# A change to a kernel

A Trainium2 kernel in Tile. Each change is traced through the code before it is run; then its result is given, and at the end why.

## The inputs

From the reference program:

~~~python
D_MODEL = 1024
BATCH = 1
SEQ = 256
DEPTH = 2
GRID_W = 64
CTX_LEN = 256
BRANCH_W = 512
N_BRANCH = 3
ML_HEADS = 4
ML_DH = 128
ML_W = ML_HEADS * ML_DH
ML_CHUNK = 64
ML_CONV = 3
DF_HEADS = 4
DF_DQK = 64
DF_DV = 128
DF_W = DF_HEADS * DF_DV
DF_QBLOCK = 128
ROPE_BASE = 10000.0
NA_HEADS = 8
NA_DH = 64
NA_W = NA_HEADS * NA_DH
NA_KH = 8
NA_KW = 16
NA_KBW = 2 * NA_KW
D_FF = 2816
EPS = 1e-6
IN_SIZES = (ML_W, ML_W, ML_W, ML_W, 4 * ML_HEADS,
            2 * DF_HEADS * DF_DQK, 2 * DF_HEADS * DF_DQK, DF_W,
            NA_W, NA_W, NA_W,
            N_BRANCH * D_MODEL)
D_IN = sum(IN_SIZES)
kernel_name = "hybrid_mlstm_diffattn_natten_macaron_dit"
_drawn_inputs = setup_inputs
def setup_inputs(seed: int = 0) -> dict:
    key = jax.random.key(seed)
    ks = jax.random.split(key, 24)
    D = D_MODEL
    def nrm(k, shape, s):
        return jax.random.normal(k, shape, jnp.float32) * s
    ib = nrm(ks[12], (DEPTH, 2, 1, ML_HEADS), 0.1)
    fb = 3.0 + 3.0 * jax.random.uniform(ks[13], (DEPTH, 2, 1, ML_HEADS), jnp.float32)
    return {
        'x': nrm(ks[0], (BATCH, SEQ, D), 1.0),
        'c': nrm(ks[1], (BATCH, D), 1.0),
        'ctx': nrm(ks[2], (BATCH, CTX_LEN, D), 1.0),
        'c_ctx': nrm(ks[3], (D,), 1.0),
        'w_ada': nrm(ks[4], (DEPTH, D, 9 * D), D ** -0.5),
        'b_ada': nrm(ks[5], (DEPTH, 9 * D), 0.02),
        'norm_g': 1.0 + nrm(ks[6], (DEPTH, 3, D), 0.05),
        'ffn_w1': nrm(ks[7], (DEPTH, 2, D, 2 * D_FF), D ** -0.5),
        'ffn_w2': nrm(ks[8], (DEPTH, 2, D_FF, D), D_FF ** -0.5),
        'w_in': nrm(ks[9], (DEPTH, D, D_IN), D ** -0.5),
        'ml_conv_w': nrm(ks[10], (DEPTH, ML_CONV, 2 * ML_W), ML_CONV ** -0.5),
        'ml_conv_b': nrm(ks[11], (DEPTH, 2 * ML_W), 0.02),
        'ml_gate_b': jnp.concatenate([ib, fb], axis=2).reshape(DEPTH, 4 * ML_HEADS),
        'ml_norm_g': 1.0 + nrm(ks[14], (DEPTH, ML_W), 0.05),
        'df_lambda': nrm(ks[15], (DEPTH, 4, DF_DQK), 0.1),
        'df_norm_g': 1.0 + nrm(ks[16], (DEPTH, DF_W), 0.05),
        'na_rel_bias': nrm(ks[17], (DEPTH, NA_HEADS, 2 * NA_KH - 1, 2 * NA_KW - 1), 0.1),
        'w_branch': nrm(ks[18], (DEPTH, N_BRANCH, BRANCH_W, D), BRANCH_W ** -0.5),
        'w_out': nrm(ks[19], (DEPTH, D, D), D ** -0.5),
        'final_g': 1.0 + nrm(ks[20], (D,), 0.05),
    }
def setup_inputs(seed=0):
    import zlib
    import numpy as np
    out = dict(_drawn_inputs(seed))
    spreads = {}
    factors = {'ml_conv_b': 8.0,
     'ml_norm_g': 4.601,
     'df_lambda': 8.0,
     'df_norm_g': 3.489,
     'na_rel_bias': 8.0}
    for name, (base, spread) in spreads.items():
        noise = np.random.default_rng([zlib.crc32(name.encode()), seed]).standard_normal(out[name].shape)
        drawn = base * np.exp(spread * noise) if base else spread * noise
        out[name] = __import__('jax').numpy.asarray(drawn.astype(out[name].dtype))
    for name, factor in factors.items():
        out[name] = (out[name] * factor).astype(out[name].dtype)
    return out
~~~

## The kernel

This version passes the check below.

~~~python
import math
from contextlib import ExitStack
import numpy as np
import concourse.bass as bass
import concourse.tile as tile
from concourse import mybir
from concourse._compat import with_exitstack
F32 = mybir.dt.float32
F32R = mybir.dt.float32r
AF = mybir.ActivationFunctionType
ALU = mybir.AluOpType
AX = mybir.AxisListType
P = 128
D = 1024
KC = D // P
L = 2
FF = 2816
NF = FF // P
NCTX = 256
NLAT = 256
T = NCTX + NLAT
NT = T // P
EPS = 1e-6
HML = 4
HDF = 4
HNA = 8
SLICES = (slice(0, NCTX), slice(NCTX, T))
W2CUT = (0, 8, 15, 22)
TILE_G = 52
MASKED = -1.0e30
class Beside:
    def __init__(self):
        self.now = []
    def add(self, gen, steps, ticks):
        self.now.append([gen, steps / max(ticks, 1), 0.0])
    def tick(self):
        for e in list(self.now):
            e[2] += e[1]
            while e[2] >= 1.0:
                e[2] -= 1.0
                if next(e[0], "end") == "end":
                    self.now.remove(e)
                    break
    def drain(self, gen=None):
        for e in list(self.now):
            if gen is None or e[0] is gen:
                for _ in e[0]:
                    pass
                self.now.remove(e)
@with_exitstack
def tile_backbone(ctx: ExitStack, tc: tile.TileContext, I, out: bass.AP):
    nc = tc.nc
    mm = nc.tensor.matmul
    ctx.enter_context(tc.manual_schedule(engines={mybir.EngineType.PE}))
    cp = ctx.enter_context(tc.tile_pool(name="cp", bufs=1))
    wp = ctx.enter_context(tc.tile_pool(name="wp", bufs=3))
    hp = ctx.enter_context(tc.tile_pool(name="hp", bufs=1))
    np_ = ctx.enter_context(tc.tile_pool(name="np", bufs=2))
    ps = ctx.enter_context(tc.tile_pool(name="ps", bufs=8, space=bass.MemoryType.PSUM))
    beside = Beside()
    tick = beside.tick
    def psum():
        return ps.tile([P, 512], F32, tag="p", name="p")
    def const(name, shape, eng=None):
        t = cp.tile(shape, F32, name="c_" + name)
        (eng or nc.scalar).dma_start(out=t, in_=I[name])
        return t
    cT = const("cT", [P, KC, 2])
    b_ada = const("b_ada", [P, L, 9, KC])
    norm_g = const("norm_g", [P, L, 3, KC])
    ident = const("ident", [P, P])
    x = cp.tile([P, KC, T], F32, name="x")
    for dt in range(KC):
        nc.scalar.dma_start(out=x[:, dt, :], in_=I["xT"][:, dt, :])
    final_g = const("final_g", [P, KC])
    ones = cp.tile([P, P], F32, name="ones")
    nc.gpsimd.memset(ones, 1.0)
    half = cp.tile([P, 8], F32, name="half")
    nc.gpsimd.memset(half, -0.5)
    modT = [cp.tile([P, 9, 2, KC], F32, name=f"modT{l}") for l in range(L)]
    amod = [cp.tile([P, 3, 2, KC], F32, name=f"amod{l}") for l in range(L)]
    gmod = [cp.tile([P, 3, 2, KC], F32, name=f"gmod{l}") for l in range(L)]
    sc = cp.tile([P, KC, 32], F32, name="sc")
    nc.gpsimd.memset(sc, 0.0)
    th = cp.tile([P, KC, 2], F32, name="cth")
    nc.scalar.activation(th, cT, AF.Tanh, scale=0.5)
    nc.vector.scalar_tensor_tensor(th, th, 1.0, cT, ALU.add, ALU.mult)
    nc.vector.tensor_scalar_mul(sc[:, :, 0:2], th, 0.5)
    def ada(l, mods):
        for mod in mods:
            pa = psum()
            for kc in range(KC):
                raw = wp.tile([P, 1024], F32, tag="raw", name="raw", bufs=4)
                nc.sync.dma_start(out=raw, in_=I["w_ada"][l, kc * P:(kc + 1) * P, mod * D:(mod + 1) * D])
                for j in range(4):
                    mm(pa[32 * j:32 * j + 32, 0:256], sc[:, kc, :], raw[:, j * 256:(j + 1) * 256],
                       start=kc == 0, stop=kc == KC - 1)
                yield
            rows = np_.tile([P, 256], F32, tag="rows", name="rows", bufs=1)
            nc.scalar.copy(rows, pa[:, 0:256])
            yield
            pt = psum()
            for q in range(2):
                nc.tensor.transpose(pt[:, q * P:(q + 1) * P], rows[:, q * P:(q + 1) * P], ident)
            v = pt[:, 0:256].rearrange("p (q j c) -> p j q c", q=2, j=4)
            for cls in range(2):
                nc.vector.tensor_tensor(
                    modT[l][:, mod, cls, :].rearrange("p (j q) -> p j q", j=4), v[:, :, :, cls],
                    b_ada[:, l, mod, :].rearrange("p (j q) -> p j q", j=4), ALU.add)
            which, what = divmod(mod, 3)
            if what == 1:
                for cls in range(2):
                    nc.vector.scalar_tensor_tensor(amod[l][:, which, cls, :], modT[l][:, mod, cls, :], 1.0,
                                                   norm_g[:, l, which, :], ALU.add, ALU.mult)
            elif what == 2:
                nc.vector.tensor_scalar_mul(gmod[l][:, which], modT[l][:, mod], 0.5 if which == 1 else 0.25)
    def split(hi, lo, src):
        nc.scalar.copy(hi, src)
        nc.vector.tensor_sub(lo, src, hi.bitcast(F32))
    def weights(src, n=1024, extra=None):
        raw = wp.tile([P, 1024], F32, tag="raw", name="raw", bufs=4)
        nc.sync.dma_start(out=raw[:, :n], in_=src)
        hi = (extra or wp).tile([P, 1024], F32R, tag="whi", name="whi")
        lo = (extra or wp).tile([P, 1024], F32R, tag="wlo", name="wlo")
        split(hi[:, :n], lo[:, :n], raw[:, :n])
        return hi, lo
    def three(dst, w, wat, a, aat, start, stop):
        mm(dst, w[0][:, wat], a[1][:, aat[0], aat[1]], start=start, stop=False)
        mm(dst, w[0][:, wat], a[0][:, aat[0], aat[1]], start=False, stop=False)
        mm(dst, w[1][:, wat], a[0][:, aat[0], aat[1]], start=False, stop=stop)
    def dense(pt, w, k0, a, at, first, last, n=KC):
        for k in range(n):
            three(pt[:, at], w, slice(k * P, (k + 1) * P), a, (k0 + k, at), first and k == 0, last and k == n - 1)
            tick()
    def split_pair(name):
        return (hp.tile([P, KC, T], F32R, tag="hhi", name="hhi"),
                hp.tile([P, KC, T], F32R, tag="hlo", name="hlo"))
    ssq = cp.tile([P, T], F32, name="ssq")
    def square_sum(dt, cs):
        if dt == 0:
            nc.scalar.activation(ssq[:, cs], x[:, dt, cs], AF.Square)
            return
        sq = np_.tile([P, 256], F32, tag="sq", name="sq", bufs=2)
        nc.scalar.activation(sq, x[:, dt, cs], AF.Square)
        nc.vector.tensor_tensor(ssq[:, cs], ssq[:, cs], sq, ALU.add)
    def rstd_rows(cs):
        n = (cs.stop - cs.start) // P
        p1 = psum()
        for t in range(n):
            mm(p1[:, t:t + 1], ssq[:, cs.start + t * P:cs.start + (t + 1) * P], ones[:, 0:1], start=True, stop=True)
        r = np_.tile([P, 4], F32, tag="r", name="r")
        nc.vector.tensor_scalar(r[:, :n], p1[:, :n], 1.0 / D, EPS, ALU.mult, ALU.add)
        nc.gpsimd.tensor_tensor(r[:, :n], r[:, :n], half[:, :n], ALU.pow)
        dg = np_.tile([P, 2, P], F32, tag="dg", name="dg", bufs=1)
        yield
        p2 = psum()
        for t in range(n):
            nc.vector.tensor_scalar_mul(dg[:, t, :], ident, r[:, t:t + 1])
            mm(p2[:, t * P:(t + 1) * P], ones, dg[:, t, :], start=True, stop=True)
        yield p2
    def norm_mod(l, which, h, cls):
        cs = SLICES[cls]
        rows = rstd_rows(cs)
        yield next(rows)
        rb = next(rows)
        for kc in range(KC):
            u = np_.tile([P, 256], F32, tag="u", name="u")
            shift = modT[l][:, 3 * which, cls, kc:kc + 1]
            nc.vector.scalar_tensor_tensor(u, x[:, kc, cs], amod[l][:, which, cls, kc:kc + 1], rb[:, 0:256],
                                           ALU.mult, ALU.mult)
            nc.scalar.activation(h[0][:, kc, cs], u, AF.Identity, bias=shift)
            nc.vector.scalar_tensor_tensor(h[1][:, kc, cs], u, shift, h[0][:, kc, cs].bitcast(F32),
                                           ALU.add, ALU.subtract)
        yield
    def residual(l, which, dt, pt, cls, nxt):
        cs = SLICES[cls]
        nc.vector.scalar_tensor_tensor(x[:, dt, cs], pt[:, cs], gmod[l][:, which, cls, dt:dt + 1],
                                       x[:, dt, cs], ALU.mult, ALU.add)
        if nxt:
            square_sum(dt, cs)
    def norm_begin(l, which, h, before):
        g = norm_mod(l, which, h, 0)
        if before:
            before(0)
        next(g)
        if before:
            before(1)
        next(g)
        if before:
            before(2)
        for _ in g:
            pass
        return norm_mod(l, which, h, 1)
    stack = {}
    def open_pool(name):
        e = stack["pool"] = ExitStack()
        return e.enter_context(tc.tile_pool(name=name, bufs=1, reuse_waits="tile"))
    def close_pool():
        stack.pop("pool").close()
    def ffn(l, i, classes, out_classes_next, before=None):
        which = 2 * i
        cs = slice(SLICES[classes[0]].start, SLICES[classes[-1]].stop)
        both = len(classes) == 2
        h = split_pair("h")
        w1 = I["w1"][l, i]
        w2 = I["w2"][l, i]
        gen = None
        if both:
            gen = norm_begin(l, which, h, before)
        else:
            for _ in norm_mod(l, which, h, classes[0]):
                pass
        pool = open_pool(f"ff{l}{i}")
        ghi = pool.tile([P, NF, T], F32R, name="ghi")
        glo = pool.tile([P, NF, T], F32R, name="glo")
        def act(j, pa, pb):
            g = pool.tile([P, T], F32, tag="g", name="g", bufs=1)[:, cs]
            nc.scalar.activation(g, pa[:, cs], AF.Tanh, scale=0.5)
            nc.vector.scalar_tensor_tensor(g, g, 1.0, pa[:, cs], ALU.add, ALU.mult)
            nc.vector.tensor_tensor(g, g, pb[:, cs], ALU.mult)
            split(ghi[:, j, cs], glo[:, j, cs], g)
        def w1_unit(k, extra=None):
            return weights(w1[k], extra=extra)
        if both:
            ws = [w1_unit(k, pool if k == 3 else None) for k in range(4)]
            pts = [psum() for _ in range(4)]
            for cls in (0, 1):
                at = SLICES[cls]
                for k in (0, 2):
                    for kc in range(KC):
                        for n in (k, k + 1):
                            three(pts[n][:, at], ws[n], slice(kc * P, (kc + 1) * P), h, (kc, at), kc == 0, kc == KC - 1)
                            tick()
                        if cls == 0 and k == 2 and kc == 3:
                            next(gen)
                    if cls == 0 and k == 0:
                        next(gen)
                    if cls == 1:
                        act(k // 2, pts[k], pts[k + 1])
        for j in range(2 if both else 0, NF):
            pts = []
            for k in (2 * j, 2 * j + 1):
                w = w1_unit(k)
                pts.append(psum())
                dense(pts[-1], w, 0, h, cs, True, True)
            act(j, *pts)
        g = (ghi, glo)
        cuts = list(zip(W2CUT, W2CUT[1:]))
        def unit(dt, u, extra=None):
            a, b = cuts[u]
            return weights(w2[dt][:, a * P:b * P], (b - a) * P, extra)
        def run(pt, w, u, at):
            a, b = cuts[u]
            dense(pt, w, a, g, at, a == 0, b == NF, b - a)
        def whole(dt):
            pt = psum()
            for u in range(len(cuts)):
                run(pt, unit(dt, u), u, cs)
            for cls in classes:
                residual(l, which, dt, pt, cls, cls in out_classes_next)
        if not both:
            for dt in range(KC):
                whole(dt)
            close_pool()
            return None
        for dt in range(KC - 2):
            whole(dt)
        p6, p6t, p7 = psum(), psum(), psum()
        for u in range(2):
            w = unit(6, u)
            run(p6, w, u, SLICES[0])
            run(p6t, w, u, SLICES[1])
        w6 = unit(6, 2, pool)
        c, t = SLICES
        run(p6, w6, 2, c)
        residual(l, which, 6, p6, 0, 0 in out_classes_next)
        w7 = [unit(7, u) for u in range(3)]
        for u in range(3):
            run(p7, w7[u], u, c)
        residual(l, which, 7, p7, 0, 0 in out_classes_next)
        def end(k):
            if k == 0:
                run(p6t, w6, 2, t)
                residual(l, which, 6, p6t, 1, 1 in out_classes_next)
            elif k == 1:
                run(p7, w7[0], 0, t)
                run(p7, w7[1], 1, t)
            else:
                run(p7, w7[2], 2, t)
                residual(l, which, 7, p7, 1, 1 in out_classes_next)
                close_pool()
        return end
    def mixers(l, before):
        full = l < L - 1
        c0 = 0 if full else NCTX
        qc = slice(c0, T)
        nq = T - c0
        qts = range(c0 // P, NT)
        lam_init = 0.8 - 0.6 * math.exp(-0.3 * l)
        allc = slice(0, T)
        wf = I["wf"][l]
        wv = I["wv"][l]
        h = split_pair("h")
        gen = norm_begin(l, 1, h, before)
        mp = open_pool(f"mx{l}")
        def small(shape, tag, bufs=2):
            return mp.tile(shape, F32, tag=tag, name=tag, bufs=bufs)
        def t2k(name):
            return mp.tile([P, T], F32, tag="t2k", name=name, bufs=17)
        def loaded(name, shape, src):
            t = mp.tile(shape, F32, name=name)
            nc.scalar.dma_start(out=t, in_=src)
            return t
        gb = loaded("gb", [P, 1], I["gate_b"][:, l:l + 1])
        cw = loaded("cw", [P, 2 * HML, 3], I["conv_w"][l])
        cb = loaded("cb", [P, 2 * HML], I["conv_b"][l])
        mg = loaded("mg", [P, 4], I["ml_g"][l])
        dfg = loaded("dfg", [P, 4], I["df_g"][l])
        def proj(tile_i, cs):
            w = weights(wf[tile_i])
            pt = psum()
            dense(pt, w, 0, h, cs, True, True)
            return pt
        def v_part(pts, w, u, ts):
            for k2 in range(2):
                kc = 2 * u + k2
                wat = slice(k2 * 512, (k2 + 1) * 512)
                for t in ts:
                    at = slice(t * P, (t + 1) * P)
                    mm(pts[t], h[0][:, kc, at], w[1][:, wat], start=kc == 0, stop=False)
                    mm(pts[t], h[0][:, kc, at], w[0][:, wat], start=False, stop=False)
                    mm(pts[t], h[1][:, kc, at], w[0][:, wat], start=False, stop=kc == KC - 1)
                    tick()
        def proj_v(vi):
            pts = [psum() for _ in range(NT)]
            for u in range(4):
                v_part(pts, weights(wv[vi, u]), u, range(NT))
            return pts
        def v_tile(name, ones_too=False):
            v = mp.tile([P, NT, HML, 132], F32, tag="v", name=name, bufs=2)
            if ones_too:
                nc.gpsimd.memset(v[:, :, :, 128:132], 1.0)
            return v
        def pow_rstd(ss, n):
            nc.vector.tensor_scalar(ss, ss, 1.0 / n, EPS, ALU.mult, ALU.add)
            nc.gpsimd.tensor_tensor(ss, ss, half[:, 0:4], ALU.pow)
        def transposed(tiles):
            pt = psum()
            for k, a in enumerate(tiles):
                nc.tensor.transpose(pt[:, k * P:(k + 1) * P], a, ident)
            return pt
        def spread(products, aux=None, steps=1, ticks=1):
            if aux:
                beside.add(aux, steps, ticks)
            for f in products:
                f()
            if aux:
                beside.drain(aux)
        ysum = mp.tile([P, KC, T], F32, name="ysum")
        def gate(i, dt, tag="tg"):
            pg = proj(28 + i * KC + dt, qc)
            t = t2k("tg2") if tag == "t2k" else mp.tile([P, T], F32, tag="tg", name="tg", bufs=2)
            nc.scalar.activation(t[:, qc], pg[:, qc], AF.Tanh, scale=0.5)
            return t
        def branch(i, d2, oT, tgs, y=None):
            w = weights(I["wb"][l, i, d2])
            for k2 in range(2):
                dt = 2 * d2 + k2
                tg = tgs[k2]
                pt = psum()
                for k in range(4):
                    three(pt[:, qc], w, slice((4 * k2 + k) * P, (4 * k2 + k + 1) * P), oT, (k, qc), k == 0, k == 3)
                    tick()
                if i == 0:
                    nc.vector.scalar_tensor_tensor(ysum[:, dt, qc], tg[:, qc], 1.0, pt[:, qc], ALU.add, ALU.mult)
                else:
                    nc.vector.scalar_tensor_tensor(tg[:, qc], tg[:, qc], 1.0, pt[:, qc], ALU.add, ALU.mult)
                    nc.vector.tensor_tensor(ysum[:, dt, qc], ysum[:, dt, qc], tg[:, qc], ALU.add)
                if y:
                    split(y[0][:, dt, qc], y[1][:, dt, qc], ysum[:, dt, qc])
        def merge(i, d2, oT):
            branch(i, d2, oT[0], [gate(i, 2 * d2 + k2) for k2 in range(2)])
        def out_pair():
            return (mp.tile([P, 4, T], F32R, tag="ohi", name="ohi", bufs=1),
                    mp.tile([P, 4, T], F32R, tag="olo", name="olo", bufs=1))
        v1 = v_tile("v1", True)
        pv1 = [psum() for _ in range(NT)]
        pg = psum()
        wv0, wv1 = weights(wv[0, 0]), weights(wv[0, 1])
        wg = weights(wf[TILE_G])
        v_part(pv1, wv0, 0, (0, 1))
        v_part(pv1, wv1, 1, (0, 1))
        next(gen)
        dense(pg, wg, 0, h, SLICES[0], True, True)
        next(gen)
        dense(pg, wg, 0, h, SLICES[1], True, True)
        z = t2k("z")
        nc.vector.tensor_scalar_add(z, pg, gb)
        v_part(pv1, wv0, 0, (2, 3))
        v_part(pv1, wv1, 1, (2, 3))
        for u in (2, 3):
            v_part(pv1, weights(wv[0, u]), u, range(NT))
        for t, pt in enumerate(pv1):
            nc.scalar.copy(v1[:, t, :, 0:128], pt.rearrange("p (h e) -> p h e", h=HML))
        e = t2k("e")
        nc.scalar.activation(e[0:64], z[0:64], AF.Abs)
        nc.scalar.activation(e[0:64], e[0:64], AF.Exp, scale=-1.0)
        nc.scalar.activation(e[0:64], e[0:64], AF.Ln, bias=1.0)
        lf = t2k("lf")
        nc.vector.scalar_tensor_tensor(lf[0:64], z[0:64], 0.0, e[0:64], ALU.min, ALU.subtract)
        def rev(a):
            return a.rearrange("p (s t) -> p s t", s=2)[:, :, ::-1]
        def fwd(a):
            return a.rearrange("p (s t) -> p s t", s=2)
        s0, si = t2k("s0"), t2k("si")
        nc.vector.tensor_copy(s0[0:32], lf[0:32])
        nc.vector.tensor_copy(fwd(s0[32:64]), rev(lf[32:64]))
        nc.vector.tensor_copy(si[0:32], z[64:96])
        nc.vector.tensor_copy(fwd(si[32:64]), rev(z[96:128]))
        def scan(a, op):
            b = t2k("scan")
            d = 1
            while d < T:
                nc.vector.tensor_copy(b[0:64, 0:d], a[0:64, 0:d])
                nc.vector.tensor_tensor(b[0:64, d:T], a[0:64, d:T], a[0:64, 0:T - d], op)
                a, b = b, (a if d > 1 else t2k("scan2"))
                d *= 2
            return a
        bc = scan(s0, ALU.add)
        gs = t2k("gs")
        nc.vector.tensor_sub(gs[0:64], si[0:64], bc[0:64])
        cm = scan(gs, ALU.max)
        ms = t2k("ms")
        nc.vector.tensor_scalar_max(ms[0:64], cm[0:64], 0.0)
        zt = t2k("zt")
        mt = mp.tile([64, T], F32, name="mt")
        nc.vector.tensor_copy(zt[0:32], gs[0:32])
        nc.vector.tensor_copy(fwd(zt[32:64]), rev(gs[32:64]))
        nc.vector.tensor_copy(mt[0:32], ms[0:32])
        nc.vector.tensor_copy(fwd(mt[32:64]), rev(ms[32:64]))
        nc.vector.tensor_tensor(zt[64:96], bc[0:32], ms[0:32], ALU.add)
        nc.vector.tensor_tensor(fwd(zt[96:128]), rev(bc[32:64]), rev(ms[32:64]), ALU.add)
        ztT = mp.tile([P, NT, 4, HML], F32, name="ztT")
        em = mp.tile([P, NT, 2, HML], F32, name="em")
        def gates_done():
            pz = transposed([zt[:, t * P:(t + 1) * P] for t in range(NT)])
            nc.vector.tensor_copy(ztT, pz.rearrange("p (t g c) -> p t g c", t=NT, g=4)[:, :, :, 0:HML])
            nc.scalar.activation(em, ztT[:, :, 2:4, :], AF.Exp, scale=-1.0)
        nc.vector.tensor_scalar_mul(mg, mg, 0.5)
        nc.vector.tensor_scalar_mul(dfg, dfg, 1.0 - lam_init)
        def conv_silu(pt, ti, cs):
            nseg = (cs.stop - cs.start) // 256
            src = pt[:, cs].rearrange("p (s t) -> p s t", s=nseg)
            y = t2k("y")
            yv = y[:, cs].rearrange("p (s t) -> p s t", s=nseg)
            nc.vector.tensor_scalar(yv, src, cw[:, ti, 1:2], cb[:, ti:ti + 1], ALU.mult, ALU.add)
            nc.vector.scalar_tensor_tensor(yv[:, :, 1:256], src[:, :, 0:255], cw[:, ti, 0:1], yv[:, :, 1:256],
                                           ALU.mult, ALU.add)
            nc.vector.scalar_tensor_tensor(yv[:, :, 0:255], src[:, :, 1:256], cw[:, ti, 2:3], yv[:, :, 0:255],
                                           ALU.mult, ALU.add)
            t = t2k("yt")
            nc.scalar.activation(t[:, cs], y[:, cs], AF.Tanh, scale=0.5)
            nc.vector.scalar_tensor_tensor(y[:, cs], t[:, cs], 1.0, y[:, cs], ALU.add, ALU.mult)
            return y
        qk = {}
        def ml_qk(hd):
            qk[hd] = (conv_silu(proj(hd, qc), hd, qc), conv_silu(proj(4 + hd, allc), 4 + hd, allc))
        reach = {}
        for a in range(NT):
            reach[0, a] = [b for b in range(NT) if b >= a and b in qts]
            reach[1, a] = [b for b in range(NT) if b in qts and
                           ((a < 2 and (b >= 2 or b <= a)) or (a >= 2 and 2 <= b <= a))]
        hs = {b: mp.tile([P, HML, P], F32, tag="hs", name="hs", bufs=4) for b in qts}
        hss = {b: mp.tile([P, 4], F32, tag="hss", name="hss", bufs=4) for b in qts}
        qscale = 0.25 * 128 ** -0.5
        def in_runs(bs):
            runs = []
            for b in bs:
                if runs and runs[-1][1] == b:
                    runs[-1][1] = b + 1
                else:
                    runs.append([b, b + 1])
            return [slice(b0 * P, b1 * P) for b0, b1 in runs]
        def ml_head(hd):
            q, k = qk.pop(hd)
            pm = []
            for dr in range(2):
                pn = psum()
                r = 32 * dr + hd
                mm(pn[:, qc], nident[0:64, r:r + 1].to_broadcast([64, P]), mt[:, qc], start=True, stop=True)
                nm = t2k("nm")
                nc.scalar.copy(nm[:, qc], pn[:, qc])
                pm.append(nm)
                yield
            pw = {}
            for a in range(NT):
                at = slice(a * P, (a + 1) * P)
                rs = slice(c0, T) if a < 2 else slice(NCTX, T)
                pS = psum()
                mm(pS[:, rs], k[:, at], q[:, rs], start=True, stop=True)
                for dr in range(2):
                    bs = reach[dr, a]
                    if not bs:
                        continue
                    w = t2k("w")
                    gcol = ztT[:, a, dr, hd:hd + 1]
                    if a in bs:
                        nc.vector.scalar_tensor_tensor(w[:, at], pm[dr][:, at], gcol, tri[:, dr, :], ALU.add, ALU.add)
                        nc.scalar.activation(w[:, at], w[:, at], AF.Exp)
                    for bb in in_runs([b for b in bs if b != a]):
                        nc.scalar.activation(w[:, bb], pm[dr][:, bb], AF.Exp, bias=gcol)
                    for bb in in_runs(bs):
                        nc.vector.scalar_tensor_tensor(w[:, bb], pS[:, bb], qscale, w[:, bb], ALU.mult, ALU.mult)
                    pw[dr, a] = w
                yield
            yield
            for b in qts:
                bb = slice(b * P, (b + 1) * P)
                pv = psum()
                for dr in range(2):
                    ks = [a for a in range(NT) if b in reach[dr, a]]
                    for a in ks:
                        mm(pv[:, 256 * dr:256 * dr + 130], pw[dr, a][:, bb], v1[:, a, hd, 0:130],
                           start=a == ks[0], stop=a == ks[-1])
                den = small([P, 2], "den", 4)
                nc.vector.tensor_copy(den, pv.rearrange("p (d c) -> p d c", d=2)[:, :, 128])
                nc.vector.scalar_tensor_tensor(den, den, -1.0, den, ALU.mult, ALU.max)
                nc.vector.tensor_tensor(den, den, em[:, b, :, hd], ALU.max)
                nc.vector.reciprocal(den, den)
                nc.vector.tensor_scalar_mul(hs[b][:, hd, :], pv[:, 0:128], den[:, 0:1])
                nc.vector.scalar_tensor_tensor(hs[b][:, hd, :], pv[:, 256:384], den[:, 1:2], hs[b][:, hd, :],
                                               ALU.mult, ALU.add)
                junk = small([P, P], "junk", 1)
                nc.scalar.activation(junk, hs[b][:, hd, :], AF.Square, accum_out=hss[b][:, hd:hd + 1])
                yield
        def normed(hs, hss):
            for b in qts:
                pow_rstd(hss[b], P)
                nc.vector.tensor_tensor(hs[b], hs[b], hss[b].unsqueeze(2).to_broadcast([P, HML, P]), ALU.mult)
        def ml_out(hd, oT):
            po = proj(8 + hd, qc)
            to = t2k("to")
            nc.scalar.activation(to[:, qc], po[:, qc], AF.Tanh, scale=0.5)
            pt = transposed([hs[b][:, hd, :] for b in qts])
            v = t2k("ov")[:, qc]
            nc.vector.tensor_scalar_mul(v, pt[:, 0:nq], mg[:, hd:hd + 1])
            nc.vector.scalar_tensor_tensor(v, to[:, qc], 1.0, v, ALU.add, ALU.mult)
            split(oT[0][:, hd, qc], oT[1][:, hd, qc], v)
        def rope(pt, cs, tag):
            y = t2k(tag)
            nc.scalar.copy(y[:, cs], pt[:, cs])
            lat = SLICES[1]
            pr = psum()
            mm(pr[:, 0:256], perm, y[:, lat], start=True, stop=True)
            t = mp.tile([P, 256], F32, tag="rt", name="rt", bufs=1)
            nc.vector.tensor_tensor(t, pr[:, 0:256], sinT, ALU.mult)
            nc.vector.tensor_tensor(y[:, lat], y[:, lat], cosT, ALU.mult)
            nc.vector.tensor_tensor(y[:, lat], y[:, lat], t, ALU.add)
            return y
        def df_qk(hd):
            pq = proj(12 + hd, qc)
            pk = proj(16 + hd, allc)
            qk[hd] = (rope(pq, qc, "dq"), rope(pk, allc, "dk"))
        ds, dss = {}, {}
        def piped(stages, items):
            state = {}
            for step in range(len(items) + len(stages) - 1):
                for s, f in enumerate(stages):
                    n = step - s
                    if 0 <= n < len(items):
                        state[n] = f(items[n], state.get(n))
                        yield
        def df_head(hd):
            q, k = qk.pop(hd)
            def scores(b, _):
                bb = slice(b * P, (b + 1) * P)
                nk = T if b >= 2 else NCTX
                es = []
                mx = small([P, 2], "dmx", 4)
                sm = small([P, 2], "dsm", 4)
                pSs = [psum(), psum()]
                for j in range(2):
                    jj = slice(64 * j, 64 * j + 64)
                    mm(pSs[j][:, 0:nk], q[jj, bb], k[jj, 0:nk], start=True, stop=True)
                for j, pS in enumerate(pSs):
                    nc.vector.reduce_max(out=mx[:, j:j + 1], in_=pS[:, 0:nk], axis=AX.X)
                    nc.vector.tensor_scalar_mul(mx[:, j:j + 1], mx[:, j:j + 1], -0.125)
                    e = t2k("de")
                    nc.scalar.activation(e[:, 0:nk], pS[:, 0:nk], AF.Exp, bias=mx[:, j:j + 1], scale=0.125,
                                         accum_out=sm[:, j:j + 1])
                    es.append(e)
                nc.vector.reciprocal(sm, sm)
                nc.vector.tensor_tensor(sm[:, 1:2], sm[:, 1:2], nlam[:, l:l + 1], ALU.mult)
                nc.vector.tensor_scalar_mul(es[0][:, 0:nk], es[0][:, 0:nk], sm[:, 0:1])
                nc.vector.scalar_tensor_tensor(es[0][:, 0:nk], es[1][:, 0:nk], sm[:, 1:2], es[0][:, 0:nk],
                                               ALU.mult, ALU.add)
                return es[0]
            def turned(b, p):
                nk = T if b >= 2 else NCTX
                pt = transposed([p[:, a * P:(a + 1) * P] for a in range(nk // P)])
                pT = t2k("pT")
                nc.scalar.copy(pT[:, 0:nk], pt[:, 0:nk])
                return pT
            def read(b, pT):
                nk = T if b >= 2 else NCTX
                po = psum()
                for a in range(nk // P):
                    mm(po[:, 0:P], pT[:, a * P:(a + 1) * P], vdv[:, a, hd * P:(hd + 1) * P],
                       start=a == 0, stop=a == nk // P - 1)
                junk = small([P, P], "junk", 1)
                nc.scalar.activation(junk, po[:, 0:P], AF.Square, accum_out=dss[b][:, hd:hd + 1])
                nc.vector.tensor_copy(ds[b][:, hd, :], po[:, 0:P])
            return piped((scores, turned, read), list(qts))
        def df_out(oT):
            for hd in range(HDF):
                pt = transposed([ds[b][:, hd, :] for b in qts])
                nc.scalar.mul(oT[0][:, hd, qc], pt[:, 0:nq], dfg[:, hd:hd + 1])
                nc.vector.scalar_tensor_tensor(oT[1][:, hd, qc], pt[:, 0:nq], dfg[:, hd:hd + 1],
                                               oT[0][:, hd, qc].bitcast(F32), ALU.mult, ALU.subtract)
        relb = I["relb"]
        def na_bias(b, hp2):
            raw = t2k("braw").rearrange("p (r c) -> p r c", c=64)
            for r2 in range(2):
                r = 2 * (b - 2) + r2
                for j in range(2):
                    src = bass.AP(relb.tensor, relb.offset + ((l * HNA + 2 * hp2 + j) * 15 + 7 - r) * 127,
                                  [[1, 64], [127, 4], [1, 64]])
                    nc.gpsimd.dma_start(out=raw[64 * r2:64 * r2 + 64, 4 * j:4 * j + 4, :], in_=src)
            bt = t2k("bias")
            nc.vector.scalar_tensor_tensor(bt.rearrange("p (r c) -> p r c", c=64),
                                           raw[:, :, ::-1], 8.0,
                                           nmask.unsqueeze(1).to_broadcast([P, 8, 64]), ALU.mult, ALU.add)
            return bt
        def na_qk(hp2):
            got = []
            for ti, cs, name in ((20 + hp2, qc, "nq"), (24 + hp2, allc, "nk")):
                pt = proj(ti, cs)
                t = t2k(name)
                nc.scalar.copy(t[:, cs], pt[:, cs])
                got.append(t)
            qk[hp2] = got
        ns, nsum = {}, {}
        def na_pair(hp2):
            q, k = qk.pop(hp2)
            bias = {b: na_bias(b, hp2) for b in (2, 3)}
            def scores(b, _):
                bb = slice(b * P, (b + 1) * P)
                nk = T if b >= 2 else NCTX
                pSs = [psum(), psum()]
                for j in range(2):
                    jj = slice(64 * j, 64 * j + 64)
                    mm(pSs[j][:, 0:nk], q[jj, bb], k[jj, 0:nk], start=True, stop=True)
                es = []
                for j, pS in enumerate(pSs):
                    hd = 2 * hp2 + j
                    if b >= 2:
                        nc.vector.tensor_tensor(pS[:, NCTX:T], pS[:, NCTX:T], bias[b][:, 256 * j:256 * (j + 1)], ALU.add)
                    mx = small([P, 1], "nmx", 4)
                    nc.vector.reduce_max(out=mx, in_=pS[:, 0:nk], axis=AX.X)
                    nc.vector.tensor_scalar_mul(mx, mx, -0.125)
                    e = t2k("ne")
                    nc.scalar.activation(e[:, 0:nk], pS[:, 0:nk], AF.Exp, bias=mx, scale=0.125,
                                         accum_out=nsum[b][:, hd:hd + 1])
                    es.append(e)
                nc.vector.reciprocal(nsum[b][:, 2 * hp2:2 * hp2 + 2], nsum[b][:, 2 * hp2:2 * hp2 + 2])
                return es
            def turned(b, es):
                nk = T if b >= 2 else NCTX
                got = []
                for e in es:
                    pt = transposed([e[:, a * P:(a + 1) * P] for a in range(nk // P)])
                    pT = t2k("nT")
                    nc.scalar.copy(pT[:, 0:nk], pt[:, 0:nk])
                    got.append(pT)
                return got
            def read(b, pTs):
                nk = T if b >= 2 else NCTX
                po = psum()
                for j, pT in enumerate(pTs):
                    hd = 2 * hp2 + j
                    for a in range(nk // P):
                        mm(po[:, 64 * j:64 * j + 64], pT[:, a * P:(a + 1) * P], vnv[:, a, hd * 64:(hd + 1) * 64],
                           start=a == 0, stop=a == nk // P - 1)
                two = slice(2 * hp2, 2 * hp2 + 2)
                nc.vector.tensor_tensor(ns[b][:, two, :], po[:, 0:128].rearrange("p (h d) -> p h d", h=2),
                                        nsum[b][:, two].unsqueeze(2).to_broadcast([P, 2, 64]), ALU.mult)
            return piped((scores, turned, read), list(qts))
        def na_out(oT):
            for k in range(4):
                pt = transposed([ns[b][:, 2 * k:2 * k + 2, :].rearrange("p h d -> p (h d)") for b in qts])
                nc.scalar.copy(oT[0][:, k, qc], pt[:, 0:nq])
                nc.vector.tensor_sub(oT[1][:, k, qc], pt[:, 0:nq], oT[0][:, k, qc].bitcast(F32))
        def do(f, *a):
            return lambda: f(*a)
        nb = len(qts)
        ml_qk(0)
        gates_done()
        for hd in range(3):
            spread([do(ml_qk, hd + 1)], ml_head(hd), 7 + nb, 16)
        vd = v_tile("vd")
        vdv = vd.rearrange("p t h c -> p t (h c)")
        def df_v():
            for t, pt in enumerate(proj_v(1)):
                nc.scalar.copy(vdv[:, t, 0:512], pt)
        spread([df_v], ml_head(3), 7 + nb, 32)
        normed(hs, hss)
        df_qk(0)
        oT = [out_pair()]
        for hd in range(HML):
            ml_out(hd, oT[0])
        for b in qts:
            ds[b] = mp.tile([P, HML, P], F32, tag="hs", name="ds", bufs=4)
            dss[b] = mp.tile([P, 4], F32, tag="hss", name="dss", bufs=4)
        for hd in range(3):
            spread([do(df_qk, hd + 1), do(merge, 0, hd, oT)], df_head(hd), 3 * nb, 38)
        vn = v_tile("vn")
        vnv = vn.rearrange("p t h c -> p t (h c)")
        def na_v():
            for t, pt in enumerate(proj_v(2)):
                nc.scalar.copy(vnv[:, t, 0:512], pt)
        spread([do(merge, 0, 3, oT), na_v], df_head(3), 3 * nb, 50)
        normed(ds, dss)
        na_qk(0)
        oT = [out_pair()]
        df_out(oT[0])
        for b in qts:
            ns[b] = mp.tile([P, HNA, 64], F32, tag="hs", name="ns", bufs=4)
            nsum[b] = small([P, HNA], "nsum", 4)
        for hp2 in range(3):
            spread([do(na_qk, hp2 + 1), do(merge, 1, hp2, oT)], na_pair(hp2), 3 * nb, 38)
        tgs = []
        spread([do(merge, 1, 3, oT)] + [lambda dt=dt: tgs.append(gate(2, dt, "t2k")) for dt in range(6)],
               na_pair(3), 3 * nb, 60)
        for dt in (6, 7):
            tgs.append(gate(2, dt, "t2k"))
        oT = [out_pair()]
        na_out(oT[0])
        y = split_pair("y")
        for d2 in range(4):
            branch(2, d2, oT[0], tgs[2 * d2:2 * d2 + 2], y)
        beside.drain()
        def out_tile(dt, pt, w, at):
            dense(pt, w, 0, y, at, True, True)
        for dt in range(KC - 3 if full else KC):
            pt = psum()
            out_tile(dt, pt, weights(I["wo"][l, dt]), qc)
            for cls in (0, 1) if full else (1,):
                residual(l, 1, dt, pt, cls, True)
        if not full:
            close_pool()
            return None
        rest = []
        for dt in range(KC - 3, KC):
            rest.append((dt, psum(), weights(I["wo"][l, dt])))
            out_tile(*rest[-1], SLICES[0])
            residual(l, 1, dt, rest[-1][1], 0, True)
        def end(k):
            dt, pt, w = rest[k]
            out_tile(dt, pt, w, SLICES[1])
            residual(l, 1, dt, pt, 1, True)
            if k == 2:
                close_pool()
        return end
    for _ in ada(0, (1, 0)):
        pass
    for dt in range(KC):
        for cls in (0, 1):
            square_sum(dt, SLICES[cls])
    nident = const("nident", [P, P])
    tri = const("tri", [P, 2, P])
    perm = const("perm", [P, P])
    cosT = const("cosT", [P, 256])
    sinT = const("sinT", [P, 256])
    nmask = const("nmask", [P, 64])
    nlam = cp.tile([P, L], F32, name="nlam")
    with tc.tile_pool(name="lamp", bufs=1) as lp:
        lv = lp.tile([P, L, 4, 64], F32, name="lv")
        nc.scalar.dma_start(out=lv, in_=I["df_lam"].unsqueeze(0).to_broadcast([P, L, 4, 64]))
        pr = lp.tile([P, L, 2, 64], F32, name="pr")
        nc.vector.tensor_tensor(pr, lv[:, :, 0::2, :], lv[:, :, 1::2, :], ALU.mult)
        ls = lp.tile([P, L, 2], F32, name="ls")
        nc.vector.tensor_reduce(out=ls, in_=pr, axis=AX.X, op=ALU.add)
        nc.scalar.activation(ls, ls, AF.Exp)
        for l in range(L):
            li = 0.8 - 0.6 * math.exp(-0.3 * l)
            nc.vector.tensor_sub(nlam[:, l:l + 1], ls[:, l, 1:2], ls[:, l, 0:1])
            nc.vector.tensor_scalar_add(nlam[:, l:l + 1], nlam[:, l:l + 1], -li)
    def vectors(*of):
        for l, mods in of:
            yield from ada(l, mods)
    end = None
    for l in range(L):
        last = l == L - 1
        beside.add(ada(l, (2, 3, 4)), 30, 480)
        end = ffn(l, 0, (0, 1), (0, 1), end)
        beside.drain()
        beside.add(ada(l, (5, 6, 7)), 30, 600)
        end = mixers(l, end)
        beside.add(vectors((l, (8,))) if last else vectors((l, (8,)), (l + 1, (0, 1))), 10 if last else 30, 300 if last else 480)
        end = ffn(l, 1, (1,) if last else (0, 1), (0, 1), end)
        beside.drain()
    rows = rstd_rows(SLICES[1])
    next(rows)
    rb = next(rows)
    for kc in range(KC):
        o = np_.tile([P, 256], F32, tag="u", name="o")
        nc.vector.scalar_tensor_tensor(o, x[:, kc, SLICES[1]], final_g[:, kc:kc + 1], rb[:, 0:256], ALU.mult, ALU.mult)
        nc.sync.dma_start(out=out[kc * P:(kc + 1) * P, :], in_=o)
def _rope():
    t = np.arange(NLAT)
    row = (t // 64).astype(np.float32)
    col = (t % 64).astype(np.float32)
    fr = (np.float32(10000.0) ** (-np.arange(0, 32, 2, dtype=np.float32) / np.float32(32))).astype(np.float32)
    ang = np.concatenate([row[:, None] * fr, col[:, None] * fr], axis=-1).astype(np.float32)
    return np.cos(ang).T.astype(np.float32), np.sin(ang).T.astype(np.float32)
def _constants():
    eye = np.eye(P, dtype=np.float32)
    s = np.arange(P)
    tri = np.zeros((P, 2, P), np.float32)
    tri[:, 0, :] = np.where(s[:, None] <= s[None, :], 0.0, MASKED)
    tri[:, 1, :] = np.where(s[:, None] >= s[None, :], 0.0, MASKED)
    cos, sin = _rope()
    cosT = np.tile(cos, (4, 1))
    sinT = np.concatenate([-sin, sin, -sin, sin], axis=0)
    perm = np.zeros((P, P), np.float32)
    for m in range(P):
        perm[m + 32 if (m // 32) % 2 == 0 else m - 32, m] = 1.0
    c = np.arange(64)
    lo = np.clip(c - 8, 0, 48)
    ok = (c[None, :] >= lo[:, None]) & (c[None, :] < lo[:, None] + 16)
    nmask = np.tile(np.where(ok, 0.0, MASKED).astype(np.float32), (2, 1))
    return dict(ident=eye, nident=-eye, tri=tri, perm=perm, cosT=cosT, sinT=np.ascontiguousarray(sinT), nmask=nmask)
def _layout(i):
    a = {k: np.asarray(v) for k, v in i.items()}
    o = {}
    def cols(v, *lead):
        return np.ascontiguousarray(np.moveaxis(v.reshape(*v.shape[:-1], -1, P), -1, 0))
    o["xT"] = np.ascontiguousarray(
        np.concatenate([a["ctx"][0], a["x"][0]], 0).T.reshape(KC, P, T).transpose(1, 0, 2))
    o["cT"] = np.ascontiguousarray(np.stack([a["c_ctx"], a["c"][0]], -1).reshape(KC, P, 2).transpose(1, 0, 2))
    o["w_ada"] = np.ascontiguousarray(a["w_ada"])
    o["b_ada"] = cols(a["b_ada"]).reshape(P, L, 9, KC)
    o["norm_g"] = cols(a["norm_g"])
    o["final_g"] = cols(a["final_g"])
    def blocks(w, n):
        lead = w.shape[:-2]
        k = w.shape[-2] // P
        w = w.reshape(*lead, k, P, n, P)
        m = len(lead)
        return np.ascontiguousarray(np.moveaxis(w, (m + 2, m + 1, m, m + 3), (m, m + 1, m + 2, m + 3))).reshape(
            *lead, n, P, k * P)
    w1 = a["ffn_w1"].reshape(L, 2, D, 2, NF, P).transpose(0, 1, 2, 4, 3, 5).reshape(L, 2, D, 2 * FF)
    o["w1"] = blocks(w1, 2 * NF)
    o["w2"] = blocks(a["ffn_w2"], KC)
    w_in = a["w_in"]
    gate = w_in[:, :, 2048:2064].reshape(L, D, 2, 2, HML)
    gpad = np.zeros((L, D, 4, 32), w_in.dtype)
    gpad[:, :, 0, :HML] = gate[:, :, 0, 1]
    gpad[:, :, 1, :HML] = gate[:, :, 1, 1]
    gpad[:, :, 2, :HML] = gate[:, :, 0, 0]
    gpad[:, :, 3, :HML] = gate[:, :, 1, 0]
    gpad = gpad.reshape(L, D, P)
    at = 2064
    mq, mk, mv, mo = (w_in[:, :, 512 * j:512 * (j + 1)] for j in range(4))
    dq, dk, dv, nq, nk, nv = (w_in[:, :, at + 512 * j:at + 512 * (j + 1)] for j in range(6))
    gates = w_in[:, :, at + 3072:]
    o["wf"] = blocks(np.concatenate([mq, mk, mo, dq, dk, nq, nk, gates, gpad], -1), TILE_G + 1)
    wv = np.stack([mv, dv, nv], 1)
    o["wv"] = np.ascontiguousarray(wv.reshape(L, 3, 4, 2, P, 512).transpose(0, 1, 2, 4, 3, 5)).reshape(L, 3, 4, P, 1024)
    wb = blocks(a["w_branch"], KC)
    o["wb"] = np.ascontiguousarray(wb.reshape(L, 3, 4, 2, P, 512).transpose(0, 1, 2, 4, 3, 5)).reshape(L, 3, 4, P, 1024)
    o["wo"] = blocks(a["w_out"], KC)
    o["conv_w"] = np.ascontiguousarray(a["ml_conv_w"].reshape(L, 3, 8, P).transpose(0, 3, 2, 1))
    o["conv_b"] = np.ascontiguousarray(a["ml_conv_b"].reshape(L, 8, P).transpose(0, 2, 1))
    gb = a["ml_gate_b"].reshape(L, 2, 2, HML)
    gbp = np.zeros((L, 4, 32), gb.dtype)
    gbp[:, 0, :HML] = gb[:, 0, 1]
    gbp[:, 1, :HML] = gb[:, 1, 1]
    gbp[:, 2, :HML] = gb[:, 0, 0]
    gbp[:, 3, :HML] = gb[:, 1, 0]
    o["gate_b"] = np.ascontiguousarray(gbp.reshape(L, P).T)
    o["ml_g"] = np.ascontiguousarray(a["ml_norm_g"].reshape(L, 4, P).transpose(0, 2, 1))
    o["df_g"] = np.ascontiguousarray(a["df_norm_g"].reshape(L, 4, P).transpose(0, 2, 1))
    o["df_lam"] = np.ascontiguousarray(a["df_lambda"])
    rel = np.zeros((L, HNA, 15, 127), a["na_rel_bias"].dtype)
    rel[:, :, :, 48:79] = a["na_rel_bias"][:, :, :, ::-1]
    o["relb"] = rel
    o.update(_constants())
    return o
def kernel(**inputs):
    import concourse.bacc as _bacc
    from concourse.bass_utils import run_bass_kernel_spmd as _run
    nc = _bacc.Bacc("TRN2", target_bir_lowering=False, num_devices=1)
    arrays, aps = {}, {}
    for name, a in _layout(inputs).items():
        arrays[f"in_{name}"] = a
        aps[name] = nc.dram_tensor(f"in_{name}", a.shape, mybir.dt.from_np(a.dtype), kind="ExternalInput").ap()
    out = nc.dram_tensor("out_0", (D, NLAT), F32, kind="ExternalOutput").ap()
    with tile.TileContext(nc) as tc:
        tile_backbone(tc, aps, out)
    r = _run(nc, [arrays], core_ids=[0])
    return np.ascontiguousarray(r.results[0]["out_0"].T).reshape(1, NLAT, D)
~~~

## The check

Each version is built for the chip and then run in the instruction-level simulator with its race detector on. The run must end, and the outputs must be finite and agree with the reference within bounds. A version can fail by a data race, a semaphore race, a deadlock, NaN or inf, wrong values, a read of memory that it has not written, or a refusal by the build. The simulator fills memory that was never written with NaN and refuses most reads of bytes that still belong to an earlier tile. Tile gives a tile its slot at its first write; tiles of one tag take their slots in the order in which the code first writes them, while other ready work may be reordered; a deadlock over slots is found when the kernel is built.

## Change 1, to the kernel above

~~~diff
--- before.py
+++ after.py
@@ -231,10 +231,8 @@
                         for n in (k, k + 1):
                             three(pts[n][:, at], ws[n], slice(kc * P, (kc + 1) * P), h, (kc, at), kc == 0, kc == KC - 1)
                             tick()
-                        if cls == 0 and k == 2 and kc == 3:
+                        if cls == 0 and k == 0 and kc in (3, KC - 1):
                             next(gen)
-                    if cls == 0 and k == 0:
-                        next(gen)
                     if cls == 1:
                         act(k // 2, pts[k], pts[k + 1])
         for j in range(2 if both else 0, NF):
@@ -389,15 +387,15 @@
         wv0, wv1 = weights(wv[0, 0]), weights(wv[0, 1])
         wg = weights(wf[TILE_G])
         v_part(pv1, wv0, 0, (0, 1))
+        next(gen)
         v_part(pv1, wv1, 1, (0, 1))
         next(gen)
         dense(pg, wg, 0, h, SLICES[0], True, True)
-        next(gen)
+        v_part(pv1, wv0, 0, (2, 3))
+        v_part(pv1, wv1, 1, (2, 3))
         dense(pg, wg, 0, h, SLICES[1], True, True)
         z = t2k("z")
         nc.vector.tensor_scalar_add(z, pg, gb)
-        v_part(pv1, wv0, 0, (2, 3))
-        v_part(pv1, wv1, 1, (2, 3))
         for u in (2, 3):
             v_part(pv1, weights(wv[0, u]), u, range(NT))
         for t, pt in enumerate(pv1):
@@ -492,6 +490,8 @@
                 nc.scalar.copy(nm[:, qc], pn[:, qc])
                 pm.append(nm)
                 yield
+            yield
+            yield
             pw = {}
             for a in range(NT):
                 at = slice(a * P, (a + 1) * P)
@@ -546,9 +546,10 @@
             nc.vector.tensor_scalar_mul(v, pt[:, 0:nq], mg[:, hd:hd + 1])
             nc.vector.scalar_tensor_tensor(v, to[:, qc], 1.0, v, ALU.add, ALU.mult)
             split(oT[0][:, hd, qc], oT[1][:, hd, qc], v)
-        def rope(pt, cs, tag):
-            y = t2k(tag)
+        def rope(y, pt, cs):
             nc.scalar.copy(y[:, cs], pt[:, cs])
+            yield
+            yield
             lat = SLICES[1]
             pr = psum()
             mm(pr[:, 0:256], perm, y[:, lat], start=True, stop=True)
@@ -556,11 +557,17 @@
             nc.vector.tensor_tensor(t, pr[:, 0:256], sinT, ALU.mult)
             nc.vector.tensor_tensor(y[:, lat], y[:, lat], cosT, ALU.mult)
             nc.vector.tensor_tensor(y[:, lat], y[:, lat], t, ALU.add)
-            return y
         def df_qk(hd):
-            pq = proj(12 + hd, qc)
-            pk = proj(16 + hd, allc)
-            qk[hd] = (rope(pq, qc, "dq"), rope(pk, allc, "dk"))
+            qk[hd] = []
+            for ti, cs, name in ((12 + hd, qc, "dq"), (16 + hd, allc, "dk")):
+                pt = proj(ti, cs)
+                y = t2k(name)
+                qk[hd].append(y)
+                g = rope(y, pt, cs)
+                next(g)
+                beside.add(g, 2, 6)
+                turning.append(g)
+        turning = []
         ds, dss = {}, {}
         def piped(stages, items):
             state = {}
@@ -694,17 +701,14 @@
             return lambda: f(*a)
         nb = len(qts)
         ml_qk(0)
-        gates_done()
-        for hd in range(3):
-            spread([do(ml_qk, hd + 1)], ml_head(hd), 7 + nb, 16)
         vd = v_tile("vd")
         vdv = vd.rearrange("p t h c -> p t (h c)")
-        def df_v():
-            for t, pt in enumerate(proj_v(1)):
-                nc.scalar.copy(vdv[:, t, 0:512], pt)
-        spread([df_v], ml_head(3), 7 + nb, 32)
+        for t, pt in enumerate(proj_v(1)):
+            nc.scalar.copy(vdv[:, t, 0:512], pt)
+        gates_done()
+        for hd in range(4):
+            spread([do(ml_qk, hd + 1) if hd < 3 else do(df_qk, 0)], ml_head(hd), 9 + nb, 16)
         normed(hs, hss)
-        df_qk(0)
         oT = [out_pair()]
         for hd in range(HML):
             ml_out(hd, oT[0])
@@ -712,12 +716,16 @@
             ds[b] = mp.tile([P, HML, P], F32, tag="hs", name="ds", bufs=4)
             dss[b] = mp.tile([P, 4], F32, tag="hss", name="dss", bufs=4)
         for hd in range(3):
+            while turning:
+                beside.drain(turning.pop())
             spread([do(df_qk, hd + 1), do(merge, 0, hd, oT)], df_head(hd), 3 * nb, 38)
         vn = v_tile("vn")
         vnv = vn.rearrange("p t h c -> p t (h c)")
         def na_v():
             for t, pt in enumerate(proj_v(2)):
                 nc.scalar.copy(vnv[:, t, 0:512], pt)
+        while turning:
+            beside.drain(turning.pop())
         spread([do(merge, 0, 3, oT), na_v], df_head(3), 3 * nb, 50)
         normed(ds, dss)
         na_qk(0)
@@ -731,10 +739,10 @@
         tgs = []
         spread([do(merge, 1, 3, oT)] + [lambda dt=dt: tgs.append(gate(2, dt, "t2k")) for dt in range(6)],
                na_pair(3), 3 * nb, 60)
-        for dt in (6, 7):
-            tgs.append(gate(2, dt, "t2k"))
+        tgs.append(gate(2, 6, "t2k"))
         oT = [out_pair()]
         na_out(oT[0])
+        tgs.append(gate(2, 7, "t2k"))
         y = split_pair("y")
         for d2 in range(4):
             branch(2, d2, oT[0], tgs[2 * d2:2 * d2 + 2], y)
@@ -761,7 +769,7 @@
             if k == 2:
                 close_pool()
         return end
-    for _ in ada(0, (1, 0)):
+    for _ in ada(0, (1,)):
         pass
     for dt in range(KC):
         for cls in (0, 1):
~~~

### Trace

1. The diff, hunk by hunk.
- `ffn`: both `next(gen)` calls move into cls 0, k 0, at kc 3 and 7; touches the class 1 halves of tags `hhi`, `hlo` and tag `p`.
- `mixers` opening: both `next(gen)` come earlier; `v_part` for tiles (2, 3) moves ahead of the second `dense(pg, ...)`; touches `pv1`, `pg`, tags `whi`, `wlo`, `p`.
- `ml_head`: two bare yields.
- `rope`, `df_qk`: `rope` becomes a generator on `beside`; new list `turning`; tags `t2k`, `rt`, `p`.
- Schedule: `proj_v(1)` into `vd` moves before `gates_done()`; `df_qk(0)` runs beside `ml_head(3)`; 9 + nb steps.
- Two drains of `turning` before `df_head`.
- `gate(2, 7)` moves after `na_out`; tag `t2k`.
- First call: `ada(0, (1, 0))` becomes `ada(0, (1,))`; touches `modT[0]`.

2. `ffn`. `norm_mod` yields twice: `yield next(rows)` after `r`, and the bare `yield` after the kc loop that writes `h[0][:, kc, cs]` and `h[1][:, kc, cs]`. Calls at kc 3 and kc 7 make two, so class 1 of `h` is written in program order before the cls 1 pass reads it. Does tag `p` overflow? `pts` holds 4, `p1` then `p2` add at most 2, `ada` holds `pa` and `pt`: 8 of 8 at worst. `p1` is freed by its `tensor_scalar` read and `p2` by the eight VectorE reads, none of which needs a later matmul. This fits.

3. `mixers` opening. `v_part(..., (0, 1))` reads `h` columns 0:256 only, written in `norm_begin`. The second `next(gen)` precedes `v_part(pv1, wv0, 0, (2, 3))`, which reads columns 256:512. Each `pv1[t]` has its own bank and its first matmul carries `start=kc == 0`. `pg` gets two closed groups in one bank, columns 0:256 then 256:512; the Trainium skill, page PSUM — Partial Sum Buffer, states that a starting matmul clears the written bits and not the data, so the first half survives to `tensor_scalar_add(z, pg, gb)`. Weights: `wv0`, `wv1`, `wg` take the three `whi` slots, and all their readers come before `weights(wv[0, 2])`. Banks: `pv1[0]`, `pv1[1]`, `p1`, `p2`, `pg`, `pv1[2]`, `pv1[3]` are 7, plus `pa`, with `p1` released early. No cycle.

4. `ml_head` yields: 2 + 2 + 4 + 1 + nb = 9 + nb, equal to the new step count. `ztT` and `em` are written by `gates_done()`, which still precedes the first `ml_head`. Tag `v` has two slots: `v1` and `vd` are live together, and `vn` is first written after `ml_head(3)` has finished with `v1`.

5. `rope`. `next(g)` emits the ScalarE copy into `y`. With 2 steps over 6 ticks, the first step reaches the second yield and the second emits the rotation. Can `df_head` read an unrotated `q` or `k`? `while turning: beside.drain(turning.pop())` stands before each of the four `df_head` calls, and `drain` runs the popped generator to its end if it is still in `self.now`. `turning = []` is bound before the first `df_qk` call. `dk` of head 0 is rotated during the `proj` ticks of `ml_out`. `rt` has one slot and each rotation is emitted whole, so its last reader precedes the next write.

6. Tag `t2k`, 17 slots, at `ml_head(3)` with nb = 4: `q`, `k`, two `nm`, eight `w`, `dq`, `dk` make 14; `zt` is released after `gates_done()`. In `ml_qk` trips: 12 plus `y`, `yt`, `y`, `yt` is at most 16, the same set of tiles as before. Moving `gate(2, 7)` later lowers the count during `na_out`, and `tgs[6:8]` is complete before `branch(2, 3, ...)`. No shortage follows.

7. The last hunk. The only writer of `modT[l][:, mod]` is in `ada`: `nc.vector.tensor_tensor(modT[l][:, mod, cls, :].rearrange(...), v[:, :, :, cls], b_ada[...], ALU.add)`. All calls after the change, run by hand:
- before the loop: (0, 1).
- l = 0: (0, 2), (0, 3), (0, 4); (0, 5), (0, 6), (0, 7); (0, 8), (1, 0), (1, 1).
- l = 1: (1, 2) to (1, 4); (1, 5) to (1, 7); (1, 8).

Layer 1 has all nine. Layer 0 has mods 1 to 8. No hunk adds (0, 0) anywhere, so `modT[0][:, 0, :, :]`, 2 × 8 floats per partition, has no writer.

8. Is it read? `ffn(0, 0, (0, 1), ...)` has `which = 0` and calls `norm_begin(0, 0, h, None)`, which runs `norm_mod(0, 0, h, 0)`. There `shift = modT[l][:, 3 * which, cls, kc:kc + 1]` is `modT[0][:, 0, 0, 0:1]` at kc = 0. It is read by `nc.scalar.activation(h[0][:, kc, cs], u, AF.Identity, bias=shift)` and by the `scalar_tensor_tensor` into `h[1]`. The same holds at kc = 4 and kc = 7, and for cls 1. `amod[0][:, 0]` comes from mod 1 and is written.

9. Does the tile have a slot, and what lies in those bytes? `modT0` is first written by mod 1, so it has its slot before the read, and the build has a tile with a writer. It lives in `cp`, under its own name, with one buffer, in the first pool opened, and is written near the start of the kernel; no printed line releases a tile whose bytes it would take over. The only pool closed before the first norm's read is `lamp`, opened after the `ada` call in program order. The mod 0 columns are therefore memory that was never written, which the simulator fills with NaN, not bytes of an earlier tile. No write to those bytes exists, so there is no second access for a race. The Trainium skill, page ScalarE: Activation LUTs, gives the activation as `func(scale * in + bias)` with a fused multiply-add, so a NaN bias gives NaN in `h[0]`; `(u + shift) - h[0]` gives NaN in `h[1]`. The first `three(pts[0][:, at], ...)` carries it into PSUM, `act` into `ghi` and `glo`, `residual` into `x`, and the final loop into `out`.

10. Weighing. Steps 2 to 6 close on their lines; the tightest place is the 8 of 8 count on tag `p`, and a slot deadlock there would be found at build, before any run, but no cycle was traced. Step 8 is a fault on every schedule, at the first norm of layer 0, ahead of all the mixer changes. The open point is its label: the read is of unwritten columns inside a live tile, filled with NaN, rather than of bytes owned by an earlier tile, which would be refused. The forecast is that the run meets NaN in `h` at the first `Identity` activation and that it spreads to the output; a refused read of unwritten memory is the second most likely report.

Verdict before the run: it produces NaN or inf (chance of passing: 2 in 100).

### Result

The version read memory that it had not written, or went out of bounds.

~~~text
RuntimeError: Attempt to read data for sbuf tensor modT0_95 (id: 14) accessed memory that's uninitialized
~~~

## Trying a fix

Steps 7 and 8 found this: `modT0_95` is `modT[0]`, whose mod 0 columns lost their only writer with `ada(0, (1,))`. Those columns must be written before the first `norm_mod` reads them, and restoring mod 0 in that call supplies them; 95 and id 14 are only labels.

~~~diff
--- before.py
+++ after.py
@@ -770,5 +770,5 @@
                 close_pool()
         return end
-    for _ in ada(0, (1,)):
+    for _ in ada(0, (1, 0)):
         pass
     for dt in range(KC):
~~~

With mod 0 back, all nine modulations of both layers have writers ahead of their readers. The call stands as in the passing version, so it adds no slot, bank or byte beyond that version. The remaining risk is a fault in the moved mixer code that this read hid, such as one in the deferred rotations. Recounting these showed no unrotated read, so a pass is likely. Chance of passing: 91 in 100.

The patched version passed the check.

The run confirms that the hunks left in build and give right outputs together; none was tested alone, and the patched version was not run on a chip. The patch cures the fault: mod 0 again has a writer before its reader. It takes back the last hunk, so the mod 0 product again precedes the `square_sum` loop. A separate `ada(0, (0,))` after that loop, before the first `ffn`, would also supply it.

## Why change 1 failed

The deciding rule comes from the message: a read of unwritten bytes as an operand like this `shift` is refused even inside a tile that another call has partly written. In the kernel before the change, the `0` in `(1, 0)` protected these reads. The message names no instruction; the reader is likely the `Identity` activation at kc = 0, cls 0, since the VectorE reader needs `h[0]` first.

By the code, a chip would be harmed too (not run): leftover SBUF bytes would be added as the shift of the first norm.

The trace in hindsight. The failure and its cause were forecast correctly; the form of the report was not. Steps 7 and 8 decided it, and both hold when recounted.

Step 9's "a NaN bias gives NaN in `h[0]`" does not describe this run: the simulator refused the read. Step 10 repeats it with "the run meets NaN in `h`" and ranked the actual report second. Both took the NaN fill to mean that the read would go through, although the check also lists a read of unwritten memory as a failure.

The result settles that open point, and since the build produced a program, also the doubt about a slot deadlock on tag `p`. The trace named no second fault, and the patched version, with the hunks of steps 2 to 6 in place, showed none.

To carry over. When a change drops an entry from a call that fills one slice of a shared table such as `modT`, list every remaining call by index and match it against the first reader of each slice.
